# A change to a kernel

A Trainium2 kernel in raw Bass. Each change is traced through the code before it is run; then its result is given, and at the end why.

## The inputs

From the reference program:

~~~python
D_MODEL = 1024
BATCH = 1
SEQ = 256
DEPTH = 1
CHUNK = 64
D_POOL = D_MODEL // 2
POOL_WINDOWS = (2, 4, 8, 16)
POOL_GROUPS = len(POOL_WINDOWS)
POOL_GROUP_DIM = D_POOL // POOL_GROUPS
D_CONV = D_MODEL // 2
CONV_WIDTH = 3
D_IN = D_POOL + 3 * D_CONV + 2 * D_MODEL
N_KEYS = 128
N_EXPERTS = N_KEYS * N_KEYS
PEER_HEADS = 8
PEER_QUERY_DIM = 256
PEER_HALF = PEER_QUERY_DIM // 2
PEER_TOPK = 16
PEER_TOKEN_BLOCK = 128
RMS_EPS = 1e-6
HEAD_DIM = 64
MIX_WIDTH = D_MODEL
RWKV_WIDTH = MIX_WIDTH // 2
MOBA_WIDTH = MIX_WIDTH - RWKV_WIDTH
RWKV_HEADS = RWKV_WIDTH // HEAD_DIM
MOBA_HEADS = MOBA_WIDTH // HEAD_DIM
DECAY_LORA = max(32, int(round(1.8 * D_MODEL ** 0.5 / 32)) * 32)
AAA_LORA = max(32, int(round(1.8 * D_MODEL ** 0.5 / 32)) * 32)
GATE_LORA = max(32, int(round(0.6 * D_MODEL ** 0.8 / 32)) * 32)
RWKV_LN_EPS = 64e-5
RWKV_PROJ = 3 * RWKV_WIDTH + DECAY_LORA + AAA_LORA + GATE_LORA
MOBA_PROJ = 3 * MOBA_WIDTH
IN_COLS = RWKV_PROJ + MOBA_PROJ
TOP_K = 4
def setup_inputs(seed=0):
    out = dict(first_inputs(seed))
    for name, value in second_inputs(seed + 1).items():
        if name != "x":
            out[name + "_2"] = value
    return out
def setup_inputs(seed=0):
    import zlib
    import numpy as np
    out = dict(_drawn_inputs(seed))
    spreads = {}
    factors = {'pool_scale': 2.718,
     'norm1_g_2': 3.817,
     'rwkv_w_up_2': 8.0,
     'rwkv_k_k_2': 36.216,
     'rwkv_k_a_2': 3.604,
     'rwkv_ln_g_2': 38.848,
     'rwkv_ln_b_2': 64.0,
     'q_norm_g_2': 6.982,
     'k_norm_g_2': 7.706,
     'b_router_2': 45.304,
     'b_gate_up_2': 64.0,
     'b_down_2': 190.288,
     'norm2_g_2': 8.0}
    for name, (base, spread) in spreads.items():
        noise = np.random.default_rng([zlib.crc32(name.encode()), seed]).standard_normal(out[name].shape)
        drawn = base * np.exp(spread * noise) if base else spread * noise
        out[name] = __import__('jax').numpy.asarray(drawn.astype(out[name].dtype))
    for name, factor in factors.items():
        out[name] = (out[name] * factor).astype(out[name].dtype)
    return out
~~~

## The kernel

This version passes the check below. Parts that the changes do not touch are left out, as marked.

~~~python
from contextlib import ExitStack
import numpy as np
import concourse.bass as bass
from concourse import mybir
F32 = mybir.dt.float32
U32 = mybir.dt.uint32
I32 = mybir.dt.int32
ALU = mybir.AluOpType
ACT = mybir.ActivationFunctionType
AX_X = mybir.AxisListType.X
P = 128
D = 1024
T = 256
TT = T // P
KD = D // P
CW = 256
CHUNK = KD * CW
SLOTS = 12
D_IN = 4096
POOL_G = 4
HEADS = 8
HP = 2 * HEADS
NK = 128
TOPK = 16
HK = HEADS * TOPK
EPS = 1e-6
PAIR = 2
NPAIR = HEADS // PAIR
W2 = 512
RW = 1824
MB = 1536
NH = 8
HD = 64
CL = 32
NC = T // CL
LN_EPS = 64e-5
NE = 32
TOPE = 4
CAP = 64
PASSES = T // CAP
FF = 1024
LIMIT = 7.0
ALPHA = 1.702
NEG = -1.0e30
LOWEST = -3.0e38
MBANK = ((4, 5), (6, 7))
V_BANK = (4, 5)
GRAM_BANK = (4, 0)
FG_BANK = (4, 5, 2, 3)
Y_BANK = (0, 1, 4, 5)
OUT_BANK = (4, 6)
N_Z = D_IN // CW
N_BR = 4
N_O1 = D // CW
N_Q = 2048 // CW
N_ADA = 6 * D // CW
N_MB = MB // CW
N_RW = -(-RW // CW)
N_O2 = D // CW
N_PROJ = N_MB + N_RW
LAST = RW % CW
ADA_PARTS = (0, 1, 3, 4, 2, 5)
N_PARTS = len(ADA_PARTS)
ADA_AT = {3: 0, 6: 1, 9: 2, 12: 3, 14: 4, 15: 5}
MB_ORDER = (0, 1, 2, 3, 4, 5)
RW_ORDER = (6, 7, 2, 3, 0, 1, 4, 5)
def stream_order():
    seq = []
    for n in range(N_Z):
        seq.append(("z", n))
        if n in ADA_AT:
            seq += [("ada", 4 * ADA_AT[n] + g) for g in range(4)]
    for kind, n in (("br", N_BR), ("o1", N_O1), ("q", N_Q), ("keys", 1)):
        seq += [(kind, i) for i in range(n)]
    for tt in range(TT):
        mb = [("mb", i, tt) for i in MB_ORDER]
        rw = [("rw", i, tt) for i in RW_ORDER]
        seq += rw + mb if tt else mb + rw
        seq += [("o2", i, tt) for i in range(N_O2)]
    return seq
STREAM = stream_order()
AT = {c: n for n, c in enumerate(STREAM)}
LAID = list(dict.fromkeys(c[:2] for c in STREAM))
ROW = {c: n for n, c in enumerate(LAID)}
C_BR, C_O1, C_Q, C_KEYS = (AT[k, 0] for k in ("br", "o1", "q", "keys"))
C_MB = C_KEYS + 1
C_MOE = len(STREAM)
# ... lines 88 to 94 stand in the diff
GB, NF = len(G_SLOTS), len(FREE)
PICKS = TT * HK
N_FIRST = N_MB + N_RW + N_O2
N_GATHER = N_FIRST + NF
LEFT = 2
LATER = tuple(G_SLOTS[(PICKS + i) % GB] for i in range(GB)) + tuple(FREE[(N_GATHER + i) % NF] for i in range(NF))
LOADS = list(range(C_Q + 2)) + [C_KEYS] + list(range(C_Q + 2, C_KEYS)) + list(range(C_MB, C_MOE))
GROUPS = ((0, 0, 1), (0, 1, 1)) + tuple((tt, h, PAIR) for tt in range(TT) for h in range(0, HEADS, PAIR))[1:]
GROUP_AT = {tt * HK + h * TOPK: g for g, (tt, h, n) in enumerate(GROUPS)}
IDX_AT = {0: 1, TOPK // 2: 2, **{c: g + 2 for c, g in GROUP_AT.items() if c}}
SELECT_AT, PIECES, EXP_PIECE = 9, 15, 9
FIRST_HALF = 11
PIECES_BY = [min(2 * c + 2, PIECES) + max(0, c + 1 - SELECT_AT) for c in range(PICKS)]
UNITS = ((0, 0), (1, 0), (0, 1), (2, 0), (1, 1), (3, 0), (2, 1), (3, 1))
UNIT = {mt: u for u, mt in enumerate(UNITS)}
BLOCKS_AT = {1: (0, 1, 2, 3), 2: (7, 8, 9, 10), 3: (16, 17, 18, 19), 4: (20, 21, 22, 23), 5: (27, 28, 31, 33),
             6: (38, 40, 42, 44), 7: (48, 50, 52, 54)}
EVAC_LAG = 2
BLOCK_OF = {c: (u, i) for u, at in BLOCKS_AT.items() for i, c in enumerate(at)}
KEPT_AT = {at[3] + 1: u for u, at in BLOCKS_AT.items()}
SCORED_AT = {at[3] + EVAC_LAG: u for u, at in BLOCKS_AT.items()}
SCORES_KEPT_AT = {at[3] + EVAC_LAG + 1: u for u, at in BLOCKS_AT.items()}
SECOND_AT, TURN_AT = 4, 5
ACT_LAG, PE_LAG = 1, 2
def first_slots():
    at = {"sum": 0, "norm": 1, "gain": 2, "norm1": 3, "xn": 4, "xres": 5, "turn": 6, "msq": 20, "msum": 21, "rms": 22, "qk": 23, "mscore0": 24, "soft": 26,
          "exp": 27, "prob0": 28, "prob1": 28, "mturn0": 30, "mturn1": 31, "att": 33,
          "mixl": 23, "loin": 24, "lora": 26, "sigw": 27, "scan": 29, "mixk": 29, "ksum": 31, "kn": 31, "exps": 32, "mixr": 32,
          "kmod": 33, "rkk": 34, "bonus": 35, "gup": 36, "mixv": 36, "kk": 37, "tilde": 38, "bon": 39, "tok": 40,
          "gram0": 42, "gram1": 43, "nt": 44, "aff": 40, "z1": 64, "wu": 65, "phi0": 71, "phi1": 72, "q2": 78, "yp": 79,
          "ys": 82, "ln1": 88, "ln2": 90, "ln3": 91, "tn0": 99, "tn1": 100, "norm2": 100, "route": 104, "wr": 8, "more": 8}
    for j in range(2 * N_MB):
        at["mb%d.%d" % (j // 2, j % 2)] = 7 + j
    for j in range(2 * N_RW):
        at["rw%d.%d" % (j // 2, j % 2)] = 19 + j
    for lv in range(1, 6):
        at["pow%d" % lv] = 42 + 4 * lv
    for c in range(4):
        at["fg%d" % c] = 67 + c
        at["st%d" % c] = 73 + 2 * c
        at["om%d" % c] = 84 + c
        at["or%d" % c] = 93 + c
    return {k: HK + 4 + v for k, v in at.items()}
SLOT = first_slots()
assert max(SLOT.values()) < PICKS
ORDER = """sum norm gain norm1 xn turn xres more rw0.0 rw0.1 rw1.0 rw1.1 mixl rw2.0 rw2.1 loin rw3.0 lora rw3.1 sigw mixk scan rw4.0 rw4.1 ksum kn
rw5.0 rw5.1 exps mixr kmod rw6.0 rw6.1 rkk rw7.0 bonus rw7.1 mixv gup kk mb0.0 mb0.1 tilde mb1.0 mb1.1 bon mb2.0 mb2.1 aff mb3.0 mb3.1 msq
mb4.0 mb4.1 msum rms mb5.0 qk mb5.1 tok mscore0 gram0 mscore1 gram1 nt soft pow1 exp pow2 prob0 prob1 mturn0 pow3 mturn1 pow4 att pow5
om0 z1 om1 wu fg0 fg1 fg2 fg3 phi0 om2 st0 phi1 st1 om3 st2 q2 yp st3 ys ln1 ln2 ln3 or0 or1 or2 or3 tn0 norm2 tn1 route""".split()
RANK = {s: i for i, s in enumerate(ORDER)}
def next_stage(prog):
    prog[1] = next(prog[0], None)
def started(gen):
    return [gen, next(gen)]
def up_to(pick, progs):
    for prog in progs:
        while prog[1] is not None and SLOT[prog[1]] <= pick:
            next_stage(prog)
def to_end(progs):
    left = [p for p in progs if p[1] is not None]
    while left:
        next_stage(min(left, key=lambda p: RANK[p[1]]))
        left = [p for p in left if p[1] is not None]
def slot_of(n):
    if n < C_Q:
        return n % SLOTS
    if n < C_KEYS:
        return Q_SLOTS[n - C_Q]
    if n == C_KEYS:
        return FREE[-1]
    i = n - C_MB
    return FREE[i % NF] if i < N_GATHER else LATER[(i - N_GATHER) % SLOTS]
def ada_runs(i):
    runs = [[0, 1]]
    for g in range(1, 4):
        if slot_of(AT["ada", 4 * i + g]) == slot_of(AT["ada", 4 * i + g - 1]) + 1:
            runs[-1][1] = g + 1
        else:
            runs.append([g, g + 1])
    return runs
COLS = {}
_at = 0
for _name, _n in (("g_mix", 8), ("pool_scale", 4), ("conv_w", 12), ("norm1_g", 8), ("mu", 16), ("w0", 4),
                  ("a0", 4), ("k_k", 4), ("k_a", 4), ("r_k", 4), ("ln_g", 4), ("ln_b", 4), ("q_g", 1),
                  ("k_g", 1), ("norm2_g", 8), ("c", 8)):
    COLS[_name] = (_at, _n)
    _at += _n
N_COLS = _at
M_GROUP, M_LORA, M_GUP, M_ROUTER = 0, 512, 1024, 2048
N_MATS = M_ROUTER + KD * NE
def build(nc, xd, stream, colsd, matsd, rowsd, badad, expert_uv, w_gate_up, w_down, bias_moe, out):
    with ExitStack() as ctx:
        def sb(name, shape, dt=F32):
            return ctx.enter_context(nc.sbuf_tensor(name, shape, dt))
        def sem(name):
            return ctx.enter_context(nc.semaphore(name))
        ring = sb("ring", [P, SLOTS, CHUNK])
        xres = sb("xres", [P, TT, D])
        gates_mats = sb("gates_mats", [P, 2 * D + N_MATS])
        gates = gates_mats[:, 0:2 * D].rearrange("p (a d) -> p a d", a=2)
        mats = gates_mats[:, 2 * D:2 * D + N_MATS]
        cols = sb("cols", [P, N_COLS])
        modcols = sb("modcols", [P, 4, KD])
        evcols = sb("evcols", [P, 2, KD])
        ident = sb("ident", [P, P])
        ones = sb("ones", [P, P])
        headblk = sb("headblk", [P, P])
        mask_st = sb("mask_st", [P, 2, CL])
        mask_ts = sb("mask_ts", [P, CL])
        ident_c = sb("ident_c", [P, CL])
        ident2 = sb("ident2", [P, HD])
        before = sb("before", [P, P])
        iota16 = sb("iota16", [P, TOPK])
        iota_slot = sb("iota_slot", [P, 2 * CAP])
        iota_e = sb("iota_e", [P, NE + 1])
        bias_of = sb("bias_of", [P, CAP])
# ... lines 211 to 217 stand in the diff
            n = int(np.prod(dims))
            assert at + n <= AR, (at, dims)
            v = arena[0:parts, at:at + n]
            if len(dims) == 2:
                v = v.rearrange("p (a b) -> p a b", a=dims[0])
            if len(dims) == 3:
                v = v.rearrange("p (a b c) -> p a b c", a=dims[0], b=dims[1])
            return v
        def col(name, i=0):
            at, n = COLS[name]
            assert i < n
            return cols[:, at + i:at + i + 1]
        xn = area(0, TT, D)
        hT = area(2048, KD, T)
        zT = area(4096, 28, T)
        PADW = 16 + T
        u_pad = area(11264, POOL_G, PADW)
        q_a = area(12352, POOL_G, PADW)
        q_b = area(13440, POOL_G, PADW)
        cnt = area(14528, POOL_G, T)
        few = cnt[:, :, 0:16]
        pT = area(15552, POOL_G, T)
        aT = area(16576, POOL_G, T)
        cv = area(17600, 4, 2 + T)
        cT = area(18632, 4, T)
        mT = area(11264, KD, T)
        gffn = area(14528, D)
        h2 = [area(0, D), area(17536, D)]
        gfin = area(18560, D)
        h2T = area(2048, KD, T)
        qT = [area(15552, 2 * PAIR, T), area(8192, 2 * PAIR, T)]
        S = area(4096, TT, HP, NK)
        cand = area(1024, PAIR, TOPK * TOPK)
        eq = area(1536, PAIR * TOPK, TOPK)
        sm = 13312
        top_s = area(sm, PAIR, 2, TOPK)
        top_i = area(sm + 64, PAIR, 2, TOPK).bitcast(U32)
        top_f = area(sm + 128, PAIR, 2, TOPK)
        fin_s = area(sm + 192, PAIR, TOPK)
        fin_p = area(sm + 224, PAIR, TOPK).bitcast(U32)
        pos_u = area(sm + 256, 2, PAIR * TOPK).bitcast(U32)
        pos_f = area(14336, 2, PAIR * TOPK)
        sel_f = area(14400, 2, PAIR * TOPK)
        diag = area(19584, 4, 64)
        peer_i = area(19904, TT, HK).bitcast(U32)
        peer_h = area(20160, TT, HK)
        peer_w = area(20416, 1, 4)
        ada_sum = area(0, 2, 4, CW)
        mrow = area(19912, 2, CW)
        brow = gates_mats[:, 512:2048].rearrange("p (i c) -> p i c", i=N_PARTS)
        rows_of = [ring[:, i, :].rearrange("p (u d) -> p u d", u=2) for i in G_SLOTS]
        stat_c = sb("stat_c", [P, KD])
        gsm = sb("gsm", [P, 4, HEADS])
        peer_g = sb("peer_g", [P, TT, HK])
        full_st = area(19656, 2, P)
        full_ts = peer_g[:, 0, :]
        def tiles(at0, at1, *dims):
            return [area(at0, *dims), area(at1, *dims)]
        xn3 = tiles(0, 17536, D)
        hT3 = tiles(3584, 18560, KD, P)
        mk = area(1024, 4, T)
        mv = area(2048, TT, W2)
        dist = area(17280, T)
        ymT = tiles(3072, 16384, 4, P)
        mq = tiles(6656, 19584, 4, P)
        msq = tiles(7168, 17536, 2, 4 * P)
        mrs = tiles(8192, 11264, 2, 4 * P)
        sc = [area(7168, NH, P), area(17536, NH, T)]
        prT = [[area(8192 + 512 * i, 4, 1, P) for i in range(2)], tiles(1024, 17536, 4, TT, P)]
        PT1 = P + 1
        pt = tiles(4608, 4096, 15, PT1)
        ps = tiles(9216, 6032, 15, P)
        r_, k_, v_ = ([s[:, 4 * i:4 * i + 4, :] for s in ps] for i in range(3))
        wd = tiles(11136, 7952, 4, P)
        aa = tiles(11648, 8464, 4, P)
        kk = tiles(12160, 8976, 4, P)
        t1 = tiles(12672, 9488, 4, P)
        t2 = tiles(13184, 10000, 4, P)
        pc = tiles(13696, 10512, 4, P)
        gg = tiles(14208, 13312, 4, P)
        bon = tiles(14720, 13824, 4, P)
        bt = tiles(15232, 14336, 4, P)
        kt_ = tiles(15744, 14848, 4, P)
        ar = tiles(16256, 15360, 4, 2, P)
        restart = tiles(0, 11024, P)
        tok = tiles(3584, 3072, 4, W2)
        wu = tiles(5632, 5120, NH, P)
        gr = tiles(6656, 6144, 2, NH, 2 * CL)
        nts = tiles(7680, 7168, NH, CL)
        si = tiles(7936, 7424, NH, 2, CL)
        pw_t = tiles(8448, 7936, NH, CL)
        az = tiles(8704, 8192, NH, 2, HD)
        phi = tiles(11776, 11264, P // CL, 4, HD)
        qt = tiles(9728, 9216, 4, P)
        yT = tiles(15232, 14336, 4, P)
        dn = tiles(5632, 7168, 4, P)
        dsq = tiles(6144, 7680, 4, P)
        drs = tiles(6656, 8192, 4, P)
        ga_t = tiles(7680, 6656, 512)
        state_a = [mats[:, 256 * i:256 * i + 256].rearrange("p (a b) -> p a b", a=4) for i in range(2)]
        states = [area(256 * i, 4, HD) for i in range(3)] + [state_a[0], state_a[1], state_a[0], area(16896, 4, HD),
                                                            area(20096, 4, HD)]
        xn4 = area(0, TT, D)
        hT4 = area(8192, KD, P)
        gmoe_first = gates[:, 1, 0:512]
        gmoe = area(9216, 512)
        xs = area(6144, W2)
        xT = area(6656, 4, P)
        ag = area(7168, 512)
        au = area(7680, 512)
        sg = area(8192, 512)
        act_t = area(8704, 4, P)
        ye = sg
        sct = area(9728, TT, P)
        oh = area(9984, TT, CAP)
        ohw = area(10112, TT, 2 * CAP)
        sel_e = area(10368, CAP)
        bmoe = area(10496, D)
        m0 = 11520
        lg = peer_g[:, 0, 64:64 + TT * NE].rearrange("p (a e) -> p a e", a=TT)
        eqe = area(m0 + 64, TT, NE)
# ... lines 339 to 346 stand in the diff
        shifted_col = peer_g[:, 0, 4 * NC:4 * NC + 15].unsqueeze(2)
        loaded_c = sem("loaded_c")
        loaded_x = [sem(f"loaded_x{i}") for i in range(TT)]
        loaded_p = sem("loaded_p")
        loaded_rows = sem("loaded_rows")
        consts = sem("consts")
        const_step = sem("const_step")
        landed = [sem(f"landed{i}") for i in range(SLOTS)]
        chunk_done = sem("chunk_done")
        vec_step = sem("vec_step")
        ms_ready = sem("ms_ready")
        std_ready = sem("std_ready")
        xn_ready = [sem(f"xn_ready{i}") for i in range(4)]
        turned = [sem(f"turned{i}") for i in range(4)]
        hT_ready = [sem(f"hT_ready{i}") for i in range(4)]
        cb_sig = sem("cb_sig")
        ada_summed = sem("ada_summed")
        ada_row = sem("ada_row")
        mod_mm = sem("mod_mm")
        mod_out = sem("mod_out")
        ev_ready = sem("ev_ready")
        z_out = sem("z_out")
        p_ready = sem("p_ready")
        group_mm = sem("group_mm")
        a_ready = sem("a_ready")
        c_ready = sem("c_ready")
        br_mm = sem("br_mm")
        m_ready = sem("m_ready")
        x_mid = sem("x_mid")
        part_mm = sem("part_mm")
        q_mm = sem("q_mm")
        q_out = sem("q_out")
        s_mm = sem("s_mm")
        s_out = sem("s_out")
        exp_in = sem("exp_in")
        exp_out = sem("exp_out")
        gate_made = sem("gate_made")
        idx_ready = sem("idx_ready")
        row_in = [sem(f"row_in{i}") for i in range(GB)]
        dot_done = sem("dot_done")
        weight_step = sem("weight_step")
        diag_ready = sem("diag_ready")
        v_done = sem("v_done")
        stored = sem("stored")
        mb_out = sem("mb_out")
        rw_out = sem("rw_out")
        msq_ready = sem("msq_ready")
        msum_mm = sem("msum_mm")
        m_norm = sem("m_norm")
        mqk_ready = sem("mqk_ready")
        sc_mm = sem("sc_mm")
        sc_read = sem("sc_read")
        mexp_in = sem("mexp_in")
        mexp_out = sem("mexp_out")
        prob_ready = sem("prob_ready")
        pr_mm = sem("pr_mm")
        prT_ready = sem("prT_ready")
        pv_mm = sem("pv_mm")
        ym_ready = sem("ym_ready")
        ps_ready = sem("ps_ready")
        lora_in = sem("lora_in")
        lora_mm = sem("lora_mm")
        sig_out = sem("sig_out")
        dec_out = sem("dec_out")
        ksq_ready = sem("ksq_ready")
        ksum_mm = sem("ksum_mm")
        kn_in = sem("kn_in")
        log_ready = sem("log_ready")
        knorm_out = sem("knorm_out")
        rkk_ready = sem("rkk_ready")
        bon_mm = sem("bon_mm")
        tilde = sem("tilde")
        tok_mm = sem("tok_mm")
        tok_ready = sem("tok_ready")
        gram_mm = sem("gram_mm")
        gram_out = sem("gram_out")
        nt_mm = sem("nt_mm")
        nt_out = sem("nt_out")
        ps_mm = sem("ps_mm")
        ps_out = sem("ps_out")
        pt_mm = sem("pt_mm")
        pt_out = sem("pt_out")
        ix_out = sem("ix_out")
        wu_mm = sem("wu_mm")
        wu_out = sem("wu_out")
        q2_out = sem("q2_out")
        yp_mm = sem("yp_mm")
        fg_mm = sem("fg_mm")
        fg_out = sem("fg_out")
        st_mm = sem("st_mm")
        st_out = sem("st_out")
        ys_mm = sem("ys_mm")
        ys_out = sem("ys_out")
        ln_mm = sem("ln_mm")
        ln_sq = sem("ln_sq")
        ln_norm = sem("ln_norm")
        y_done = sem("y_done")
        router_mm = sem("router_mm")
        gmoe_moved = sem("gmoe_moved")
        wr_out = sem("wr_out")
        hT_more = sem("hT_more")
        wexp_in = sem("wexp_in")
        wexp_out = sem("wexp_out")
        picks_ready = sem("picks_ready")
        count_ready = sem("count_ready")
        loaded_b = sem("loaded_b")
        oh_ready = sem("oh_ready")
        ohw_ready = sem("ohw_ready")
        sel_ready = sem("sel_ready")
        g_mm = sem("g_mm")
        xs_ready = sem("xs_ready")
        xt_mm = sem("xt_mm")
        xT_ready = sem("xT_ready")
        gu_mm = sem("gu_mm")
        xt_scaled = sem("xt_scaled")
        up_ready = sem("up_ready")
        rk_made = sem("rk_made")
        gate_ready = sem("gate_ready")
        gu_read = sem("gu_read")
        sg_ready = sem("sg_ready")
        act_ready = sem("act_ready")
        at_mm = sem("at_mm")
        actT_ready = sem("actT_ready")
        y_mm = sem("y_mm")
        ye_ready = sem("ye_ready")
        sct_mm = sem("sct_mm")
        sct_ready = sem("sct_ready")
        sum_mm = sem("sum_mm")
        acc_done = sem("acc_done")
        out_ready = sem("out_ready")
        def uses(n):
            return 16 * sum(slot_of(m) == slot_of(n) for m in range(n + 1))
        def slot(n):
            return ring[:, slot_of(n), :]
        def wide(n):
# ... lines 482 to 489 stand in the diff
        def place(at):
            if at in in_arena:
                return area(in_arena[at], 2, CHUNK)
            if at == GATES_MATS:
                return gates_mats[:, 0:2 * CHUNK].rearrange("p (a c) -> p a c", a=2)
            lo, hi = in_ring[at]
            return ring[:, lo:hi + 1:hi - lo, :]
# ... lines 497 to 503 stand in the diff
        def last_pass_place(q):
            return ((NE - 1) * E_PAIRS + q) % PLACES
        def further_passes(eng, work):
            eng.wait_ge(count_ready, 1)
            count = eng.value_load(most_i[0:1, 0:1], min_val=0, max_val=T)
            with eng.If(count > CAP):
                with eng.Fori(1, PASSES) as p:
                    with eng.If(count > p * CAP):
                        work(p)
        block = ctx.enter_context(nc.Block())
        @block.sync
        def _(sp):
            sp.dma_start(cols[:], colsd).then_inc(loaded_c, 16)
            for tt in range(TT):
                sp.dma_start(xres[:, tt, :], xd[tt * P:(tt + 1) * P, :]).then_inc(loaded_x[tt], 16)
            held = {}
            for n in LOADS:
                if C_MB + N_GATHER <= n < C_MB + N_GATHER + GB:
                    sp.wait_ge(v_done, PICKS - GB + (n - C_MB - N_GATHER) + 1)
                elif slot_of(n) in held:
                    sp.wait_ge(chunk_done, held[slot_of(n)] + 1)
                if n == C_MB + N_FIRST:
                    sp.wait_ge(v_done, PICKS - LEFT)
                held[slot_of(n)] = n
                kind = STREAM[n][:2]
                width = KD * LAST if kind == ("rw", N_RW - 1) else CHUNK
                sp.dma_start(slot(n)[:, 0:width], stream[ROW[kind], :, 0:width]).then_inc(landed[slot_of(n)], 16)
            def pair(e, q, at):
                if q < GU_PAIRS:
                    src = w_gate_up[e, q * 2 * P:(q + 1) * 2 * P, :].rearrange("(p i) c -> p i c", i=2)
                else:
                    r = (q - GU_PAIRS) * 4 * P
                    src = w_down[e, r:r + 4 * P, :].rearrange("(p i k) c -> p i (k c)", i=2, k=2)
                sp.dma_start(place(at), src).then_inc(pair_in(at)[0], 16)
            for m in range(PLACES):
                if m in in_ring:
                    sp.wait_ge(chunk_done, max(n for n in range(C_MOE) if slot_of(n) in in_ring[m]) + 1)
                elif m == 4:
                    sp.wait_ge(pv_mm, TT)
# ... lines 543 to 548 stand in the diff
                    sp.wait_ge(router_mm, TT + 1)
                else:
                    sp.wait_ge(chunk_done, AT["o2", N_O2 - 1, TT - 1] + 1)
                pair(m // E_PAIRS, m % E_PAIRS, m)
            for m in range(PLACES, AHEAD * E_PAIRS):
                sp.wait_ge(chunk_done, C_MOE + (m - PLACES + 1))
                pair(m // E_PAIRS, m % E_PAIRS, m % PLACES)
            with sp.Fori(0, (NE - AHEAD) // ROUND) as i:
                for k in range(ROUND * E_PAIRS):
                    m = AHEAD * E_PAIRS + k
                    sp.wait_ge(chunk_done, i * (ROUND * E_PAIRS) + (C_MOE + m - PLACES + 1))
                    pair(i * ROUND + m // E_PAIRS, m % E_PAIRS, m % PLACES)
            def experts(p):
                with sp.Fori(0, NE) as e:
                    for q in range(E_PAIRS):
                        sp.wait_ge(chunk_done, (p * NE + e) * E_PAIRS + (C_MOE + q - E_PAIRS + 1))
                        pair(e, q, last_pass_place(q))
            further_passes(sp, experts)
            sp.wait_ge(out_ready, 1)
            for tt in range(TT):
                sp.dma_start(out[tt * P:(tt + 1) * P, :], xres[:, tt, :]).then_inc(stored, 16)
            sp.wait_ge(stored, 16 * TT)
        @block.gpsimd
        def _(pool):
            made = [0]
            def make(ins):
                made[0] += 1
                ins.then_inc(const_step, 1)
                pool.wait_ge(const_step, made[0])
            def number(out, pattern, base=0, by_row=0):
                return pool.iota(out, pattern, base=base, channel_multiplier=by_row,
                                 allow_small_or_imprecise_dtypes=True)
            def keep(m, src, pattern, op, base=0, by_row=0):
                return pool.affine_select(out=m, in_=src, compare_op=op, fill=0.0, base=base, pattern=pattern,
                                          channel_multiplier=by_row)
            make(pool.memset(ident[:], 0.0))
            make(pool.memset(ones[:], 1.0))
            make(pool.affine_select(out=ident[:], in_=ident[:], compare_op=ALU.not_equal, fill=1.0, base=0,
                                    pattern=[[-1, P]], channel_multiplier=1))
            make(pool.memset(gates_mats[:, 0:2 * D], 0.0))
            make(number(few, [[0, POOL_G], [1, 16]], base=1))
            for g in range(POOL_G):
                make(pool.memset(cnt[:, g, 16:], 0.5 ** (g + 1)))
            make(number(iota16[:], [[1, TOPK]]))
            make(pool.memset(stat[:, 6:7], EPS))
            make(pool.memset(stat[:, 7:8], LN_EPS))
            make(number(iota_slot[:], [[0, 2], [1, CAP]], base=1))
            make(number(iota_e[:], [[1, NE + 1]]))
            make(number(bias_of[:], [[0, CAP]], by_row=1))
            hb = headblk[:].rearrange("p (b c) -> p b c", b=2)
            make(keep(hb, ones[:].rearrange("p (b c) -> p b c", b=2), [[-HD, 2], [0, HD]], ALU.is_ge, by_row=1))
            make(keep(hb, hb, [[HD, 2], [0, HD]], ALU.is_ge, base=HD - 1, by_row=-1))
            make(keep(before[:], ones[:], [[1, P]], ALU.is_gt, by_row=-1))
            in_chunks = [[-CL, P // CL], [0, CL]]
            for m, op in ((0, ALU.is_gt), (1, ALU.is_ge)):
                mm = full_st[:, m, :]
                make(keep(mm, ones[:], [[1, P]], op, by_row=-1))
                mm = mm.rearrange("p (b c) -> p b c", c=CL)
                make(keep(mm, mm, in_chunks, ALU.is_ge, by_row=1))
            mm = full_ts
            make(keep(mm, ones[:], [[-1, P]], ALU.is_gt, by_row=1))
            mm = mm.rearrange("p (b c) -> p b c", c=CL)
            make(keep(mm, mm, [[CL, P // CL], [0, CL]], ALU.is_ge, base=CL - 1, by_row=-1))
            pool.sem_inc(consts, 1)
            for c in range(PICKS):
                b, tt, k = c % GB, c // HK, c % HK
                if c in IDX_AT:
                    pool.wait_ge(idx_ready, IDX_AT[c])
                if c >= GB:
                    pool.wait_ge(v_done, c - GB + 1)
                else:
                    pool.wait_ge(chunk_done, max(n for n in range(C_MB) if slot_of(n) == G_SLOTS[b]) + 1)
                pool.indirect_dma_start(ring[:, G_SLOTS[b], :], None, expert_uv,
                                        bass.IndirectOffsetOnAxis(peer_i[:, tt, k:k + 1], 0)).then_inc(row_in[b], 16)
                if c == HK:
                    make(number(dist, [[1, T]], base=-P, by_row=-1))
                    pool.affine_select(out=dist, in_=dist, compare_op=ALU.is_ge, fill=NEG, base=P, pattern=[[-1, T]],
                                       channel_multiplier=1).then_inc(consts, 1)
        @block.scalar
        def _(act):
# ... lines 629 to 672 left out
            for n in range(N_Z):
# ... lines 674 to 677 left out
                elif n < 8:
# ... lines 679 to 731 left out
            def attention(tt):
# ... lines 733 to 735 left out
                for q, dst in enumerate((mq[tt], mk[:, :, a:b], mv[:, tt, :].rearrange("p (a t) -> p a t", a=4))):
# ... lines 737 to 864 left out
            act.wait_ge(ys_mm, 2 * TT)
# ... lines 866 to 886 left out
        def _(dve):
# ... lines 888 to 1126 left out
            def attention(tt):
# ... lines 1128 to 1131 left out
                for i, src in enumerate((mq[tt], mk[:, :, tt * P:(tt + 1) * P])):
# ... lines 1133 to 1163 left out
            def mixer(tt):
# ... lines 1165 to 1355 left out
                for j, b0 in enumerate(FG_BANK[0::2]):
# ... lines 1357 to 1380 left out
                for j in range(2):
                    dve.wait_ge(ys_mm, 2 * tt + j + 1)
# ... lines 1383 to 1422 left out
            others = selections(range(1, len(GROUPS)))
            first = [started(attention(0)), started(mixer(0))]
            for c in range(PICKS):
# ... lines 1426 to 1428 left out
                for _ in range(PIECES_BY[c] - (PIECES_BY[c - 1] if c else 0)):
                    next(others, None)
# ... lines 1431 to 1442 left out
            def router_weights():
                ordered(dve.tensor_reduce(most, psum[:, 6, TT * NE:TT * NE + NE], AX_X, ALU.max))
                dve.tensor_copy(most_i, most).then_inc(count_ready, 1)
# ... lines 1446 to 1509 left out
        def _(pe):
# ... lines 1511 to 1578 left out
            def branches(tt, ks):
                ts = slice(tt * P, (tt + 1) * P)
                for k in ks:
# ... lines 1582 to 1587 left out
                    elif k == 0:
# ... lines 1589 to 1599 left out
            def mixed_out(tt):
                pe.wait_ge(m_ready, KD * (tt + 1))
                for n in range(N_O1):
# ... lines 1603 to 1612 left out
                    elif n % 2:
                        last.then_inc(part_mm, 1)
            def query_block(u, i):
# ... lines 1616 to 1629 left out
                elif i == 1 and tt == TT - 1:
# ... lines 1631 to 1679 left out
            def attention(tt):
                nkt = tt + 1
                B0, B1 = MBANK[tt]
                for p, i in enumerate(MB_ORDER):
# ... lines 1684 to 1749 left out
            def mixer(tt):
# ... lines 1751 to 1761 left out
                for p, i in enumerate(RW_ORDER):
# ... lines 1763 to 1818 left out
                for i, src in enumerate((ar[tt][:, :, 0, :], bt[tt], kt_[tt], ps[tt][:, 8:12, :])):
# ... lines 1820 to 1824 left out
                for i, src in enumerate((bt[tt], kt_[tt])):
# ... lines 1826 to 1939 left out
                for ch in range(P // CL):
# ... lines 1941 to 1949 left out
                    if ch % 2:
                        last.then_inc(ys_mm, 1)
# ... lines 1952 to 2045 left out
            def expert(it, f, pair):
                pe.wait_ge(xT_ready, f + 1)
                for kt in range(GU_CHUNKS):
# ... lines 2049 to 2052 left out
                    for gu in range(2):
                        for h in range(2):
                            at = gu * FF + h * 512
                            last = pe.matmul(psum[CAP * h:CAP * h + CAP, gu, :], x, w[:, at:at + 512],
                                             start=False, stop=(kt == GU_CHUNKS - 1), skip_group_check=True)
                    if kt % 2 and kt < GU_CHUNKS - 1:
# ... lines 2059 to 2075 left out
                for q in range(DN_CHUNKS):
                    if q % 2 == 0:
                        both = pair(GU_PAIRS + q // 2)
# ... lines 2079 to 2100 left out
            def first_pass(rounds, m0):
                def pair(q):
                    m = m0 + q
                    on, before = pair_in(m % PLACES)
                    pe.wait_ge(on, rounds * (16 * ROUND * E_PAIRS // PLACES) + (before + 16 * (m // PLACES + 1)))
                    return place(m % PLACES)
                return pair
            def further(it):
                def pair(q):
                    at = last_pass_place(q)
                    on, before = pair_in(at)
                    pe.wait_ge(on, it * 16 + (before + 16 * (((NE - 1) * E_PAIRS + q) // PLACES + 1 - (NE - 1))))
                    return place(at)
                return pair
            def front(p):
                f0 = p * (NE + 1)
                biases(f0)
                front_gather(f0)
                idle_products(1, 7, 2)
                front_turn(f0)
                idle_products(1, 7)
            def experts(p):
                front(p)
                with pe.Fori(0, NE) as e:
                    expert(p * NE + e, p * (NE + 1) + e, further(p * NE + e))
            front(0)
            for e in range(AHEAD):
                expert(e, e, first_pass(0, e * E_PAIRS))
            with pe.Fori(0, (NE - AHEAD) // ROUND) as i:
                for k in range(AHEAD, AHEAD + ROUND):
                    expert(i * ROUND + k, i * ROUND + k, first_pass(i, k * E_PAIRS))
            further_passes(pe, experts)
def kernel(**inputs):
    from concourse import bacc
    from concourse.bass_utils import run_bass_kernel_spmd
    a = {n: np.asarray(v) for n, v in inputs.items()}
    f = np.float32
    def chunks(w):
        n = w.shape[1] // CW
        return w.reshape(KD, P, n, CW).transpose(2, 1, 0, 3).reshape(n, P, CHUNK)
    def branch(w):
        return w.reshape(4, P, 2, 512).transpose(2, 1, 0, 3).reshape(2, P, CHUNK)
    pool_b, conv_b = branch(a["w_branch_pool"][0]), branch(a["w_branch_conv"][0])
    keys = a["sub_keys"][0].reshape(HP, NK, P).transpose(2, 0, 1).reshape(1, P, CHUNK)
    w2 = a["w_in_2"][0]
    whole = RW - LAST
    last = np.concatenate([w2[:, whole:RW].reshape(KD, P, LAST).transpose(1, 0, 2).reshape(P, KD * LAST),
                           np.zeros((P, CHUNK - KD * LAST), f)], axis=1)[None]
    w2 = np.concatenate([w2[:, RW:], w2[:, :whole]], axis=1)
    paired = np.arange(D).reshape(KD // 2, P, 2).transpose(0, 2, 1).reshape(D)
    ada_at = np.arange(6 * D).reshape(6, D)
    ada_at[3:5] = ada_at[3:5][:, paired]
    ada_at = ada_at.reshape(-1)
    w_ada = chunks(a["w_ada_2"][0][:, ada_at])
    parts = {
        "z": chunks(a["w_in"][0]), "br": np.concatenate([pool_b[0:1], conv_b[0:1], pool_b[1:2], conv_b[1:2]]),
        "o1": chunks(a["w_out"][0]), "q": chunks(a["w_q"][0]), "keys": keys,
        "ada": np.concatenate([w_ada[4 * i:4 * i + 4] for i in ADA_PARTS]),
        "mb": chunks(w2[:, :MB]), "rw": np.concatenate([chunks(w2[:, MB:]), last]), "o2": chunks(a["w_out_2"][0])}
    stream = np.stack([parts[kind][n] for kind, n in LAID])
    def column(v, n):
        v = v.reshape(-1)
        return np.concatenate([v, np.zeros(n * P - v.size, f)]).reshape(n, P).T
    vectors = {
        "g_mix": a["g_mix"], "pool_scale": a["pool_scale"], "conv_w": a["conv_w"], "norm1_g": a["norm1_g_2"],
        "mu": a["rwkv_mu_2"], "w0": a["rwkv_w0_2"], "a0": a["rwkv_a0_2"], "k_k": a["rwkv_k_k_2"],
        "k_a": a["rwkv_k_a_2"], "r_k": a["rwkv_r_k_2"], "ln_g": a["rwkv_ln_g_2"], "ln_b": a["rwkv_ln_b_2"],
        "q_g": np.tile(a["q_norm_g_2"].reshape(-1), 2), "k_g": np.tile(a["k_norm_g_2"].reshape(-1), 2),
        "norm2_g": a["norm2_g_2"].reshape(-1)[paired], "c": a["c_2"]}
    cols = np.concatenate([column(vectors[n], COLS[n][1]) for n in COLS], axis=1)
    group = a["pool_group_w"][0].transpose(1, 0, 2).reshape(P, 512)
    lora = np.concatenate([a["rwkv_w_up_2"][0], a["rwkv_a_up_2"][0]], axis=0)
    gup = np.concatenate([a["rwkv_g_up_2"][0], np.zeros((2 * P - 160, W2), f)]).reshape(2, P, W2)
    gup = gup.transpose(1, 0, 2).reshape(P, 2 * W2)
    router = a["w_router_2"][0][paired].reshape(KD, P, NE).transpose(1, 0, 2).reshape(P, KD * NE)
    mats = np.concatenate([group, lora, gup, router], axis=1)
    rows = np.concatenate([a["g_ffn"].reshape(-1), a["g_final"].reshape(-1), a["b_router_2"].reshape(-1)])[None]
    bada = a["b_ada_2"].reshape(-1)[ada_at].reshape(N_PARTS, 4, CW)[list(ADA_PARTS)].transpose(1, 0, 2).reshape(4, N_PARTS * CW)
    expert_uv = np.concatenate([a["expert_u"][0], a["expert_v"][0]], axis=1)
    bg = a["b_gate_up_2"][0]
    bias_moe = np.concatenate([bg[:, :FF], bg[:, FF:], a["b_down_2"][0]], axis=0)
    arrays = {
        "x": a["x"][0], "stream": stream, "cols": cols, "mats": mats, "rows": rows, "bada": bada,
# ... lines 2184 to 2190 stand in the diff
    build(nc, *args, out)
    r = run_bass_kernel_spmd(nc, [{"in_" + n: v for n, v in arrays.items()}], core_ids=[0])
    return r.results[0]["out"].reshape(1, T, D)
~~~

## The check

Each version is built for the chip and then run in the instruction-level simulator with its race detector on. The run must end, and the outputs must be finite and agree with the reference within bounds. A version can fail by a data race, a semaphore race, a deadlock, NaN or inf, wrong values, a read of memory that it has not written, or a refusal by the build. The simulator fills memory that was never written with NaN and refuses most reads of bytes that still belong to an earlier tile.

## Change 1, to the kernel above

~~~diff
--- before.py
+++ after.py
@@ -88,7 +88,7 @@
 GU_CHUNKS = KD
 DN_CHUNKS = 4
 E_CHUNKS = GU_CHUNKS + DN_CHUNKS
-E_PAIRS, GU_PAIRS, ROUND, AHEAD = E_CHUNKS // 2, GU_CHUNKS // 2, 5, 2
+E_PAIRS, GU_PAIRS, ROUND, AHEAD = E_CHUNKS // 2, GU_CHUNKS // 2, 11, 10
 Q_SLOTS = (0, 1, 2, 4, 0, 1, 2, 4)
 FREE = (0, 1, 2, 4, 3)
 G_SLOTS = tuple(sorted(set(range(SLOTS)) - set(FREE)))
@@ -211,7 +211,7 @@
         brow_r = sb("brow_r", [P, NE])
         stat = sb("stat", [P, 16])
         picks = sb("picks", [P, TT, NE])
-        AR = 20480
+        AR = 24256
         arena = sb("arena", [P, AR])
         psum = ctx.enter_context(nc.psum_tensor("psum", [P, 8, 512], F32))
         def area(at, *dims, parts=P):
@@ -339,8 +339,8 @@
         wts = area(m0 + 192, TT, NE)
         rank = area(m0 + 256, TT, NE + 1)
         wsum = area(m0 + 392, 2, TT)
-        most = area(m0 + 452, 1)
-        most_i = area(m0 + 453, 1).bitcast(I32)
+        most = area(10432, 1)
+        most_i = area(10433, 1).bitcast(I32)
         mx = gsm[:, 0:2, :]
         top8 = peer_g[:, 0, 48:48 + 8 * TT].rearrange("p (a b) -> p a b", a=TT)
         pl = peer_g[:, 0, 0:4 * NC].rearrange("p (a b) -> p a b", a=4)
@@ -482,8 +482,8 @@
             return slot(n).rearrange("p (k c) -> p k c", k=KD)
         def slots_of(j):
             return sorted((slot_of(C_MOE + j), slot_of(C_MOE + j + 1)))
-        in_ring = {at: slots_of(2 * i) for i, at in enumerate((0, 1, 2, 3, 6, 7))}
-        in_arena = {4: 2048, 5: 16384, 8: 12288}
+        in_ring = {at: slots_of(2 * i) for i, at in enumerate((0, 1, 2, 3, 7, 8))}
+        in_arena = {4: 2048, 5: 20160, 6: 16064, 9: 11968}
         GATES_MATS = len(in_ring) + len(in_arena)
         PLACES = GATES_MATS + 1
         assert ROUND * E_PAIRS % PLACES == 0 and (NE - AHEAD) % ROUND == 0
@@ -497,7 +497,7 @@
         def pair_in(at):
             others = sorted(in_arena) + [GATES_MATS]
             if at in others:
-                n_sem = in_ring[others.index(at)][1]
+                n_sem = list(in_ring.values())[others.index(at)][1]
             else:
                 n_sem = in_ring[at][0]
             return landed[n_sem], 16 * sum(slot_of(n) == n_sem for n in range(C_MOE))
@@ -543,6 +543,8 @@
                     sp.wait_ge(yp_mm, TT)
                     sp.wait_ge(fg_mm, 4 * TT)
                 elif m == 5:
+                    sp.wait_ge(ys_mm, 2 * TT)
+                elif m == 6:
                     sp.wait_ge(chunk_done, AT["o2", 0, TT - 1] + 1)
                 elif m == GATES_MATS:
                     sp.wait_ge(gmoe_moved, 1)
@@ -2184,7 +2186,7 @@
         "expert_uv": expert_uv, "w_gate_up": a["w_gate_up_2"][0],
         "w_down": a["w_down_2"][0], "bias_moe": bias_moe}
     arrays = {n: np.ascontiguousarray(v) for n, v in arrays.items()}
-    nc = bacc.Bacc("TRN2", target_bir_lowering=False, num_devices=1)
+    nc = bacc.Bacc("TRN2", target_bir_lowering=False, num_devices=1, dynamic_dma_scratch_size=2048)
     args = [nc.dram_tensor("in_" + n, v.shape, mybir.dt.from_np(v.dtype), kind="ExternalInput").ap()
             for n, v in arrays.items()]
     out = nc.dram_tensor("out", (T, D), F32, kind="ExternalOutput").ap()
~~~

### Trace

1. The hunks in order.
 - `ROUND, AHEAD` go from 5, 2 to 11, 10. This touches the SP and PE expert loops.
 - `AR` goes from 20480 to 24256 words.
 - `most`, `most_i` move from 11972, 11973 to 10432, 10433.
 - `in_ring` keys become 0,1,2,3,7,8. `in_arena` becomes {4:2048, 5:20160, 6:16064, 9:11968}. Hence `GATES_MATS` is 10 and `PLACES` is 11.
 - `pair_in` takes the semaphore through `list(in_ring.values())`.
 - SP place 5 waits `ys_mm >= 2 * TT`, and place 6 takes over the `o2` 0 wait.
 - The DMA scratch becomes 2048 bytes.

2. Loop arithmetic. `E_PAIRS` is 6. The assert needs 66 % 11 == 0 and 22 % 11 == 0, and both hold. On SP, m = 0..10 are first fills, m = 11..59 are unrolled, and `Fori(0, 2)` has k = 0..65, m = 60..125.
 - First trip, i=0, k=0: the wait is C_MOE+50, meaning pair 49 is done. Place 60%11 = 5 last held pair 49 (49%11 = 5). The source is expert 10, q 0.
 - i=1, k=65: m=125, the wait is 66+C_MOE+115, meaning pair 180 is done. The new pair is 191, and 191%11 = 4 = 180%11. The source is expert 11+20 = 31, q 5. All 192 pairs are loaded once.

3. PE side. `rounds * (16 * 66 // 11)` is 96 per round, so six refills per place. For pair 60 (place 5) the wait is before+16*6, and loads 5,16,27,38,49,60 are six. For i=1, m=125 the wait is 96+16*(11+1) = 288 over before. Place 4 gets pairs 4,15,..,191, which is 18 loads, 288. The counts agree.

4. Further passes. `last_pass_place(q)` is (186+q)%11 = 10,0,1,2,3,4, all distinct. SP waits pair (p*32+e)*6+q-6. For p=1, e=0 that is pair 186+q, the occupant of that place. The PE wait at q=0, it=32 is 512+16*(17-31) = 288 = 16*18. Place 10 had 17 loads, so the next is the 18th. For q=1, 187//11+1 = 18 gives 16*19. Both agree.

5. Are the eleven semaphores distinct? C_MOE-C_MB = 36, so slot_of(C_MOE+j) is LATER[(13+j)%12]. PICKS%7 = 4 gives LATER = 9,10,11,5,6,7,8,4,3,0,1,2. The pairs are 0:(10,11), 1:(5,6), 2:(7,8), 3:(3,4), 7:(0,1), 8:(2,9). The ring places use 10,5,7,3,0,2. `others` = [4,5,6,9,10] use 11,6,8,4,1. No two share. The old dictionary index would have failed at key 4, and the list form gives (0,1) for it. The slice for (2,9) is 2:10:7, two slots.

6. Can a borrowed semaphore still be waited on for stream chunks? Slots 10,11,5,6,7,8,4,3,0,1,2,9 hold offsets 24..35 in turn. Place 5 borrows landed[6]. Its last stream chunk is offset 27, and place 1's `chunk_done` wait already covers it. Places 6 (slot 8, offset 29) and 9 (slot 4, offset 30) follow places 2 and 3. Place 10 borrows landed[1], offset 33, covered by place 7. Each increment follows the older waits.

7. Place 5, words 20160..24256. Above 20480 nothing else lives. Below are `peer_h` 20160..20416, `peer_w` 20416..20420, `mrow` up to 20424, and the eighth state at 20096..20352. The question is whether `ys_mm` 4 suffices. The increment sits at `if ch % 2: last.then_inc(ys_mm, 1)`, so 4 arrives with chunk 3 of tt=1, the reader of the eighth state. The Trainium skill's TensorE page says matmuls complete in program order, so earlier state reads are finished too. A further state for chunk 8 has no entry in the eight-item `states`. `peer_h` serves the picks, whose result feeds xres for tile 1 and so the tile-1 mixer. The pick-phase readers are upstream of these products. The state reader lines themselves are left out, but the printed names leave no later one.

8. Place 6, words 16064..20160, waits `chunk_done` for `o2` 0 of tile 1. The old place 5 had 16384..20480 under that wait. New here are 16064..16384, inside `ar[1]` (15360..16384). `ar[1]` feeds the tok, gram, nt and yp stages, and all precede `y_done`. The `or0` products wait for `y_done`, so `o2` 0 finishing means `yT[1]` was made and `ar[1]` is dead. `ymT[1]` at 16384..16896 is read by the om0..om3 products, which ORDER puts before or0. `peer_i` ends at 20160 and its gathers are complete.

9. Place 9, words 11968..16064, falls in the `else` branch: the last `o2` chunk of tile 1. It holds `yT[1]` 14336..14848, read by that chunk. New words 11968..12288 were `phi[1]` (11264..12288) and `mrs[1]`, both earlier. Router data: `rank` ends at 11842 and `wsum` at 11916, so both stay below 11968. The old `most` at 11972 would be overwritten, which explains its move.

10. New `most`, words 10432 and 10433. `sel_e` ends at 10368+64 = 10432 and `bmoe` starts at 10496. `ohw` ends at 10368. `t2[1]` (10000..10512) covers the words, but belongs to the mixer, finished before the router product that `most` reduces. The writer is `dve.tensor_reduce(most, ...)`, then `most_i` with `count_ready`. Readers wait `count_ready`, 1. No weight place covers 10432.

11. SP order and deadlock. Place 5's `ys_mm` wait blocks places 6..10, but every stream chunk is already issued by LOADS, so PE reaches `ys_mm` 4 and then `o2` without a MoE pair. Place 10 waits `gmoe_moved` and `router_mm`, which are both produced before experts. No cycle.

12. Space in bytes per partition. ring 98304, xres 8192, gates_mats 4352*4 = 17408, cols 94*4 = 376, modcols 128, evcols 64: 124472. ident, ones, headblk 1536; mask_st 256; mask_ts 128; ident_c 128; ident2 256; before 512; iota16 64; iota_slot 512; iota_e 132; bias_of 256: 128252. brow_r 128, stat 64, picks 256: 128700. arena 97024: 225724. stat_c 32, gsm 128, peer_g 1024: 226908. The SBUF page gives 224 KiB = 229376. Less 2048 scratch it is about 227,200, under 300 bytes spare. Rounding cols and iota_e to 32 bytes costs 36. It fits. With 16 KiB scratch it would not.

13. Does a 2048-byte scratch hold the gathers? The only SWDGE traffic is `pool.indirect_dma_start`, 128 rows each, at most seven in flight. The DMA page puts each ring over 16 partitions with 16-byte descriptors: 2048 entries per ring against about 7*(128+16) = 1008 if a row is one descriptor. How the builder splits an 8 KiB row is not stated by the Trainium skill, and this stays the one open margin.

14. Other engines' expert loops are left out. The printed users of `AHEAD`, `ROUND` and `PLACES` are consistent. The riskiest new access is place 5's early write at 20160, closed by `sp.wait_ge(ys_mm, 2 * TT)` against the eighth state's last read. No fault was found, and the forecast is a pass, with residual doubt in the scratch size and the margin of under 300 bytes.

Verdict before the run: it passes the check (chance of passing: 86 in 100).

### Result

The version passed the check. It also gave the right result on a Trainium2 chip.

## Why change 1 passed

A near version failed with a data race:

~~~text
RaceCondition: Single-core race (core 0)
WRITE(arena) without proper synchronization with prior op WRITE(arena) that updates landed4 to 192, but this WRITE only waited on landed4 >= 176. The prior op is SDMA packets on HWDGE queue of SP (qSPDynamicHW) engines 0,1,2,3,4,5,6,7,8,9,10,11,12,13,14,15 (#105 on engine 0).
Prior Instruction I-251 :  SP DMACopy wait:S[chunk_done]>=93 out=[dt.float32@arena_set+11968:[[24256, 128], [1, 4096]]] in=[dt.float32@in_w_gate_up_set+3670016:[[4096, 128], [1, 4096]]] queue=qSPDynamicHW mode=Copy oob_is_err=True cce_op=AluOpType.bypass single_packet=False ant_dge_precooked=True  update:S[landed4]+=16
[cut]
~~~

From that version to this one:

~~~diff
--- before.py
+++ after.py
@@ -340,6 +340,6 @@
         rank = area(m0 + 256, TT, NE + 1)
         wsum = area(m0 + 392, 2, TT)
-        most = area(m0 + 452, 1)
-        most_i = area(m0 + 453, 1).bitcast(I32)
+        most = area(10432, 1)
+        most_i = area(10433, 1).bitcast(I32)
         mx = gsm[:, 0:2, :]
         top8 = peer_g[:, 0, 48:48 + 8 * TT].rearrange("p (a b) -> p a b", a=TT)
~~~

The easiest break is `most`. `in_arena` puts place 9 at 11968..16064. In the near version `most = area(m0 + 452, 1)` is word 11520+452 = 11972, inside that place. Its first fill waits only for `chunk_done` 93: C_MOE is 57+36 = 93, the end of tile 1's last `o2` chunk. Nothing there orders the fill against the Vector write of `most`.

The message shows this. I-251 writes 4096 words at `arena_set+11968` from `w_gate_up` at 3670016 = 1·2097152 + 3·524288, which is expert 1, q 3, m = 9. Place 9 borrows slot 4's semaphore, so landed4 goes from 176 to 192. The later WRITE waited only for 176. Its instruction is cut off; it is likely the `tensor_reduce` into `most` or the copy into `most_i`, since those are the only lines that differ.

`most = area(10432, 1)` and `most_i = area(10433, 1)` put both in the gap between `sel_e` (ends at 10432) and `bmoe` (starts at 10496), and no arena weight place covers it. The rule, from the message, is that the write of a DMA on SP's queue and an engine's later write to the same bytes need a wait between them.

The 20160 place is held by `sp.wait_ge(ys_mm, 2 * TT)`; the `peer_h` words under it also follow the stream loads' `v_done` waits, which reach PICKS. A version without the `ys_mm` wait is not run.

The trace in hindsight. The forecast was right. Steps 9 and 10 decided it: step 9 saw that the old `most` at 11972 would fall in place 9, and step 10 placed the new words between 10432 and 10496. Step 7 leaned on left-out state reads and on a guess that the pick readers are "upstream of these products"; the printed `v_done` waits before the last stream loads close that for picks. Steps 8 and 11 rested partly on left-out mixer and router lines. The pass and the chip run settle step 13's open doubt for these inputs: a 2048-byte scratch served the gathers. They also settle step 12's fit. The riskiest access named in step 14 was the write at 20160, whereas the near version broke at 11968.

To carry over. When a prefetch buffer grows or moves in a hand-addressed arena, compare its full range with every small scalar written after the fill's wait is met, and move any scalar inside it to a gap that no buffer live at that time covers.
